# A change to a kernel

A Trainium2 kernel in raw Bass. Each change is traced through the code before it is run; then its result is given, and at the end why.

## The inputs

From the reference program:

~~~python
D_MODEL = 2048
BATCH = 1
SEQ = 256
DEPTH = 1
D_MIX = D_MODEL
D_LRU = D_MIX // 2
D_RWKV = D_MIX - D_LRU
LRU_HEADS = 8
LRU_HEAD_DIM = D_LRU // LRU_HEADS
CONV_WIDTH = 4
LRU_C = 8.0
RWKV_HEAD_DIM = 64
RWKV_HEADS = D_RWKV // RWKV_HEAD_DIM
DECAY_LORA = 64
AAA_LORA = 64
GATE_LORA = 160
RWKV_COLS = 3 * D_RWKV + DECAY_LORA + AAA_LORA + GATE_LORA
IN_COLS = 2 * D_LRU + RWKV_COLS
PEER_HEADS = 8
PEER_NKEYS = 128
PEER_EXPERTS = PEER_NKEYS * PEER_NKEYS
PEER_DQ = 256
PEER_DHALF = PEER_DQ // 2
PEER_TOPK = 16
PEER_BLOCK = 128
NORM_EPS = 1e-6
GN_EPS = 64e-5
kernel_name = "hybrid_rglru_rwkv7_peer"
~~~

The reference program's inputs, by name, type and shape:

~~~text
x: float32 [1, 256, 2048]
norm1_g: float32 [1, 2048]
w_in: float32 [1, 2048, 5408]
conv_w: float32 [1, 4, 1024]
conv_b: float32 [1, 1024]
lru_wa: float32 [1, 8, 128, 128]
lru_ba: float32 [1, 1024]
lru_wi: float32 [1, 8, 128, 128]
lru_bi: float32 [1, 1024]
lru_lambda: float32 [1, 1024]
rwkv_mu: float32 [1, 3360]
rwkv_w0: float32 [1, 1024]
rwkv_w2: float32 [1, 64, 1024]
rwkv_a0: float32 [1, 1024]
rwkv_a2: float32 [1, 64, 1024]
rwkv_g2: float32 [1, 160, 1024]
rwkv_k_k: float32 [1, 1024]
rwkv_k_a: float32 [1, 1024]
rwkv_r_k: float32 [1, 16, 64]
rwkv_lnx_w: float32 [1, 1024]
rwkv_lnx_b: float32 [1, 1024]
w_out: float32 [1, 2048, 2048]
norm2_g: float32 [1, 2048]
peer_wq: float32 [1, 2048, 2048]
peer_keys: float32 [1, 8, 2, 128, 128]
peer_u: float32 [1, 16384, 2048]
peer_v: float32 [1, 16384, 2048]
normf_g: float32 [2048]
~~~

## The kernel

This version passes the check below. Parts that the changes do not touch are left out, as marked.

~~~python
from contextlib import ExitStack
import numpy as np
import concourse.bass as bass
from concourse import mybir
F32 = mybir.dt.float32
F32R = mybir.dt.float32r
U32 = mybir.dt.uint32
BF16 = mybir.dt.bfloat16
ALU = mybir.AluOpType
ACT = mybir.ActivationFunctionType
AX_X = mybir.AxisListType.X
P = 128
SEQ = 256
NT2 = SEQ // P
D = 2048
KC = D // P
PIECE = 1024
D_LRU = 1024
CT = D_LRU // P
LORA_TILES = 3
GROUPS = 4
# ... lines 22 to 25 left out
NR = 5
# ... lines 27 to 38 left out
def w_in_order():
# ... lines 40 to 43 left out
    for g in range(1, GROUPS):
        order += group(g) + lru[3 * (g - 1):3 * g]
    return order + lru[9:]
ORDER = w_in_order()
N_IN = len(ORDER)
N_OUT = KC
N_Q = KC
# ... lines 51 to 53 left out
T_OUT = N_IN
T_Q = T_OUT + N_OUT
T_U = T_Q + N_Q
T_V = T_U + N_U
# ... lines 58 to 73 left out
N_GATHER = 6
V_RAWS, V_HIS = 4, 3
V_FIRST, V_EVERY = 10, 6
# ... lines 77 to 82 stand in the diff
RWKV_JOBS = ["zw", "za", "gate", "ss", "kb", "bsum", "vt", "bt", "kt",
             "m1_0", "m1_1", "m3_0", "m3_1", "m2_0", "m2_1"]
for _lv in range(1, 6):
    RWKV_JOBS += [f"y{_lv}_0", f"y{_lv}_1"]
    for _half in range(2):
        RWKV_JOBS += [f"{_kind}{_lv}_{_half}" for _kind in (("t", "tt") if _lv < 5 else ("tt",))]
RWKV_JOBS += ["r0", "yc0", "st0", "sa0", "r1", "st1", "sa1", "r2", "yc1", "st2", "sa2", "r3", "sa3"]
RWKV_JOBS += ["yt"]
def psum_plan():
# ... lines 92 to 95 left out
    for g in range(GROUPS):
# ... lines 97 to 106 left out
    for c in range(CT):
# ... lines 108 to 110 left out
    for t in range(N_Q):
        names.append(("tile", T_Q + t, (T_Q + t) % 2))
        names.append(("sub", t, 2 + t % 4))
    for t in range(N_U):
        names.append(("tile", T_U + t, t % NR))
# ... lines 116 to 119 left out
    for name, i, bank in names:
# ... lines 121 to 126 left out
    for (name, i), (bank, _) in PLAN.items():
# ... lines 128 to 132 left out
def hybrid_layer_kernel(nc, a, out):
    ctx = ExitStack()
    with ctx:
        sems = {}
        def sem(name):
            if name not in sems:
                sems[name] = ctx.enter_context(nc.semaphore(name))
            return sems[name]
# ... lines 141 to 150 left out
        lo = [at(f"lo{i}", [P, PIECE], F32R, raw_at + 4 * PIECE * i) for i in range(NR)]
        hi = [place(f"hi{i}", [P, PIECE], F32R) for i in range(NR)]
        hT_at = base[0]
        hT = place("hT", [P, 2, KC, SEQ], F32R)
        hT_hi, hT_lo = hT[:, 0], hT[:, 1]
# ... lines 156 to 162 left out
        xpad = at("xpad", [P, SEQ + 3], F32, idx_at + 1024)
        diag = [at(f"diag{i}", [P, P], F32, idx_at + o) for i, o in enumerate((448, 2080))]
        mshift_at = base[0]
        mshift = [place(f"mshift{i}", [P, 1 + SEQ]) for i in range(2)]
# ... lines 167 to 171 left out
        def ar(name, first, shape, dt=F32):
            assert first + int(np.prod(shape[1:])) * (2 if dt == BF16 else 4) // 4 <= ARENA_F, name
            return at(name, shape, dt, ARENA + 4 * first)
# ... lines 175 to 189 left out
        wai = nx("wai", [P, 2, CT, P])
        xc = nx("xc", [P, CT, SEQ])
        gate = nx("gate", [P, CT, SEQ])
        yR_hi = nx("yR_hi", [P, CT, SEQ], F32R)
# ... lines 194 to 199 stand in the diff
        inv_at = f[0]
        iP = nx("iP", [P, 2, SEQ])
        kk = nx("kk", [P, 2, SEQ])
# ... lines 203 to 241 left out
        TK = TOPK_TILE * SEQ
        qT = [ar(f"qT{i}", TK + i * SEQ, [P, SEQ]) for i in range(2)]
# ... lines 244 to 319 left out
        raw_in = [sem(f"raw_in{i}") for i in range(NR)]
        hi_done, lo_done, mm_done = sem("hi_done"), sem("lo_done"), sem("mm_done")
        block = ctx.enter_context(nc.Block())
        def col(name, i=0, n=1):
            first = COLS[name][0] + i
            return cols[:, first:first + n]
# ... lines 326 to 331 left out
        omu, oka, psp = idxT[:, 0, 0:27], idxT[:, 0, 32:40], idxT[:, 0, 40:48]
        sp = [idxT[:, 0, 48 + 8 * i:56 + 8 * i] for i in range(7)]
        def bank(name, i):
            return ps[:, PLAN[name, i][0]]
        def freed(name, i):
            return free[PLAN[name, i][0]]
        def wait_full(eng, name, i):
            b, n = PLAN[name, i]
            if name == "tile":
                eng.wait_ge(mm_done, 2 * i + 2)
            else:
                eng.wait_ge(full[b], FULLS[name, i])
        def wait_free(eng, name, i):
            b, n = PLAN[name, i]
            if n:
                eng.wait_ge(free[b], n)
        def wait_read(eng, name, i):
            b, n = PLAN[name, i]
            eng.wait_ge(free[b], n + 1)
        def wait_raw(eng, n, it=0, step=2 * NR):
            eng.wait_ge(raw_in[n % NR], it * (16 * step // NR) + 16 * (n // NR + 1))
        def wait_slot(eng, n, it=0, step=2 * NR):
            eng.wait_ge(mm_done, it * step + (n - NR + 1))
# ... lines 355 to 357 left out
        def dest(t):
            kind, c = ORDER[t]
            if kind == "lora":
                return lora[:, c]
            return rkv[(c // 2) % 2][:, "rkv".index(kind), c % 2]
        @block.sync
        def _(sync):
            xv = a["x"].rearrange("o (t p) d -> p (o t) d", p=P)
            for t in range(NT2):
                for q in range(2):
                    part = slice(PIECE * q, PIECE * q + PIECE)
                    sync.dma_start(x_sb[:, t, part], xv[:, t, part]).then_inc(sem(f"x_in{t}_{q}"), 16)
# ... lines 370 to 372 left out
            def load(n, src):
                if n >= NR:
                    sync.wait_ge(mm_done, n - NR + 1)
                sync.dma_start(raw[n % NR][:, :], src).then_inc(raw_in[n % NR], 16)
# ... lines 377 to 389 left out
            def load_v(k):
                i, half = k // 2, k % 2
                cols_v = slice(PIECE * half, PIECE * half + N_V_COLS[half])
                sync.wait_ge(mm_done, 2 * T_V + max(k - 2 * V_RAWS + 1, 0))
# ... lines 394 to 413 left out
            sync.wait_ge(mm_done, 2 * T_V - 4)
            for g in range(N_FIRST):
                load_one_i(g)
            sync.wait_ge(mm_done, 2 * T_V)
# ... lines 418 to 444 left out
        def _(pool):
            pool.wait_ge(mm_done, 2)
# ... lines 447 to 451 left out
            pool.wait_ge(mm_done, 6)
# ... lines 453 to 459 left out
            pool.wait_ge(mm_done, 12)
# ... lines 461 to 465 left out
            pool.wait_ge(sem("yR_lo"), GROUPS)
# ... lines 467 to 484 left out
            def cast_rows(c):
                if c < N_CAST:
                    pool.wait_ge(mm_done, 2 * T_V - 4 + c // 2)
# ... lines 488 to 539 left out
        def _(act):
            def mark(ins, name, value):
                ins.then_inc(sem(name), 1)
                act.wait_ge(sem(name), value)
            def hi_piece(n, it=0, step=2 * NR):
# ... lines 545 to 547 left out
                nc.scalar.activation(hi[n % NR][:, :], raw[n % NR][:, :], ACT.Copy).then_inc(hi_done, 1)
            def norm_root(i):
                act.wait_ge(sem("ssq_done"), i)
                nc.scalar.activation(sd, ssq, ACT.Sqrt, scale=1.0 / D, bias=eps_c).then_inc(
# ... lines 552 to 559 left out
            def turned_hi(job, gain):
                for j in range(8):
                    wait_full(act, job, j)
                    for c in range(2):
                        ins = nc.scalar.activation(hT_hi[:, 2 * j + c], bank(job, j)[
                            :, c * SEQ:(c + 1) * SEQ], ACT.Copy, scale=col(gain, 2 * j + c))
# ... lines 566 to 568 left out
            for t in range(NT2):
# ... lines 570 to 574 left out
                nc.scalar.activation(sd[:, t:t + 1], ssq[:, t:t + 1], ACT.Sqrt, scale=1.0 / D,
                                     bias=eps_c).then_inc(sem("row_root"), 1)
            hi_piece(0)
            hi_piece(1)
            act.wait_ge(sem("cols_in"), 16)
# ... lines 580 to 600 stand in the diff
                if t:
                    result(t - 1)
# ... lines 603 to 609 stand in the diff
                        sem("lora_act"), 1)
                if t == 6:
                    act.wait_ge(sem("lam_abs"), 1)
                    nc.scalar.activation(sp[1], sp[0], ACT.Exp, scale=-1.0).then_inc(sem("lam_exp"), 1)
                    act.wait_ge(sem("lam_u"), 1)
                    nc.scalar.activation(sp[3], sp[2], ACT.Ln).then_inc(sem("lam_ln"), 1)
            for g in range(GROUPS):
                marks = list(MARKS[g])
                def m(step):
                    if step in ROOM[g]:
                        tile(marks.pop(0))
# ... lines 621 to 623 left out
                for c in range(2):
                    ins = nc.scalar.activation(
                        w65[:, 4 * c:4 * c + 4, 1:65],
                        bank("zw", g)[:, c * SEQ:(c + 1) * SEQ].rearrange("p (k t) -> p k t", t=CHUNK),
                        ACT.Tanh, scale=0.5, bias=hw0[:, 2 * g + c:2 * g + c + 1])
                ins.then_inc(freed("zw", g), 1)
                wait_full(act, "za", g)
                for c in range(2):
                    ins = nc.scalar.activation(aT[:, c], bank("za", g)[:, c * SEQ:(c + 1) * SEQ],
                                               ACT.Tanh, scale=0.5, bias=ha0[:, 2 * g + c:2 * g + c + 1])
                ins.then_inc(freed("za", g), 1)
                wait_full(act, "gate", g)
                nc.scalar.activation(gT[:, :, :].rearrange("p c t -> p (c t)"), bank("gate", g),
                                     ACT.Copy).then_inc(freed("gate", g), 1)
                act.wait_ge(sem("scan_done"), g + 1)
                nc.scalar.activation(iP[:, :, :].rearrange("p c (k t) -> p (c k) t", t=CHUNK),
                                     P65[:, :, 1:65], ACT.Exp, scale=0.5 * EXPM).then_inc(
                    sem("ip_done"), 1)
                act.wait_ge(sem("ip_done"), g + 1)
                nc.scalar.activation(P65[:, :, :], P65[:, :, :], ACT.Exp, scale=-0.5 * EXPM).then_inc(
# ... lines 644 to 650 left out
                for name, dst in (("vt", Vt), ("bt", Bt), ("kt", Kt)):
                    wait_full(act, name, g)
                    nc.scalar.activation(dst[:, :, :, :].rearrange("p c k t -> p (c k t)"),
                                         bank(name, g), ACT.Copy).then_inc(freed(name, g), 1)
                m(4)
                for lv in range(1, 6):
                    for half in range(2):
                        for name, dst in (("t", Tm), ("tt", TT)):
# ... lines 659 to 662 left out
                            nc.scalar.activation(
                                dst[:, 4 * half:4 * half + 4].rearrange("p a b -> p (a b)"),
                                bank(job, g)[:, 0:4 * CHUNK], ACT.Copy).then_inc(freed(job, g), 1)
                for c in range(4):
                    rows = slice(64 * (c % 2), 64 * (c % 2) + 64)
                    wait_full(act, f"r{c}", g)
                    nc.scalar.activation(Rm[rows, :, :].rearrange("p a b -> p (a b)"),
                                         bank(f"r{c}", g)[rows, 0:256], ACT.Copy).then_inc(
# ... lines 671 to 679 left out
                nc.scalar.activation(yR_hi[:, 2 * g:2 * g + 2, :], yT[:, :, :], ACT.Copy).then_inc(
# ... lines 681 to 686 left out
            act.wait_ge(sem("yR_lo"), GROUPS)
            for c in range(CT):
# ... lines 689 to 691 left out
                nc.scalar.activation(li[:, c], bank("lru", c)[:, SEQ:2 * SEQ], ACT.Tanh, scale=0.5,
                                     bias=hbi[:, c:c + 1]).then_inc(freed("lru", c), 1)
# ... lines 694 to 709 left out
            for h in range(2):
                act.wait_ge(sem("yL_f32"), h + 1)
                nc.scalar.activation(lru_part(yL_hi, h), lru_part(lt, h), ACT.Copy).then_inc(
# ... lines 713 to 716 left out
            for t in range(NT2):
# ... lines 718 to 723 left out
                nc.scalar.activation(sd[:, t:t + 1], ssq[:, t:t + 1], ACT.Sqrt, scale=1.0 / D,
                                     bias=eps_c).then_inc(sem("row_root"), 1)
            turned_hi("x2", "g2")
            def scores_out(t):
                wait_full(act, "sub", t)
                nc.scalar.activation(sub[:, :, t, :], bank("sub", t)[:, 0:2 * P].rearrange(
                    "p (a b) -> p a b", a=2), ACT.Copy).then_inc(freed("sub", t), 1)
            for t in range(N_Q):
                hi_piece(2 * (T_Q + t) + 2)
                hi_piece(2 * (T_Q + t) + 3)
                if t >= 2:
# ... lines 735 to 741 stand in the diff
            def scores_in(i, part=slice(0, SEQ)):
                wait_full(act, "tile", T_U + i)
                nc.scalar.activation(Zq[:, i // 4, part, i % 4], bank("tile", T_U + i)[:, part],
                                     ACT.Copy).then_inc(sem("z_in"), 1)
            for i in range(N_U):
                if i < N_U - 1:
                    hi_piece(2 * (T_U + i) + 2)
                    hi_piece(2 * (T_U + i) + 3)
# ... lines 750 to 763 left out
                if i == U_FIRST:
                    for q in range(3):
                        wait_full(act, "idx", q)
                        nc.scalar.activation(idxT[:, q], bank("idx", q)[:, 0:SEQ], ACT.Copy).then_inc(
                            freed("idx", q), 1)
            def v_hi(k):
# ... lines 770 to 772 left out
                act.wait_ge(mm_done, 2 * T_V + max(k - 2 * V_HIS + 1, 0))
                nc.scalar.activation(vhi[i % V_HIS][:, cols_v], vraw[i % V_RAWS][:, cols_v],
                                     ACT.Copy).then_inc(hi_done, 1)
            def one_hot_jt(g):
                wait_jcast(act, g)
                if g < N_FIRST:
                    act.wait_ge(mm_done, 2 * T_V - 3 + g // 2)
                elif g < N_FIRST + 2:
                    act.wait_ge(mm_done, 2 * T_V)
# ... lines 782 to 788 left out
            def gates_in(g):
                act.wait_ge(sem("gates_made"), g + 1)
                nc.scalar.activation(
                    Zq[:, :, TOK4 * g:TOK4 * g + TOK4, :].rearrange(
                        "p q t k -> p q (t k)").rearrange("p q (k t) -> p q k t", k=4),
                    gate_bank(g).rearrange("p (t q k) -> p q k t", t=TOK4, k=4), ACT.Copy).then_inc(
                    sem("gates_placed"), 1)
            def weights_turned(t):
                act.wait_ge(sem("wT_out"), t + 1)
                nc.scalar.activation(wT[:, t], sum_bank(t)[:, 0:P], ACT.Copy).then_inc(
# ... lines 799 to 803 left out
            wait_read(act, "tile", T_U + N_U - 1)
            scores_in(N_U - 1, LAST_TOKENS[1])
            for s in range(N_TOK4 + S_LAG + 1):
                if s % 2 == 0 and N_FIRST <= s + 1 < N_TOK4:
                    one_hot_jt(s + 1)
                if s % 2 and 3 <= s <= N_TOK4 + 1:
                    b = (s - 3) // 2
                    act.wait_ge(sem("picks_summed"), 2 * b + 2)
                    nc.scalar.activation(wgt[:, 8 * b:8 * b + 8], wgt[:, 8 * b:8 * b + 8],
                                         ACT.Gelu_apprx_tanh).then_inc(sem("gelu_done"), 1)
# ... lines 814 to 821 left out
            def act_hi(q, part=slice(0, 4)):
                if q >= 2:
                    act.wait_ge(mm_done, 2 * T_V + 8 * (q - 1))
                nc.scalar.activation(
                    a_hi[q % 2][:, part, :].rearrange("p k (g t) -> p k g t", t=TOK4),
                    Zq[:, q].rearrange("p t k -> p (t k)").rearrange(
                        "p (g k t) -> p k g t", k=4, t=TOK4)[:, part], ACT.Copy).then_inc(
# ... lines 829 to 864 left out
        def _(dve):
# ... lines 866 to 871 left out
            def mark(ins, name, value):
                ins.then_inc(sem(name), 1)
                dve.wait_ge(sem(name), value)
            def out_of(ins, name, i):
                ins.then_inc(freed(name, i), 1)
                wait_read(dve, name, i)
            def lo_piece(n, it=0, step=2 * NR):
                dve.wait_ge(hi_done, it * step + (n + 1))
                V.tensor_tensor(lo[n % NR][:, :], raw[n % NR][:, :], hi[n % NR][:, :].bitcast(F32),
                                ALU.subtract).then_inc(lo_done, 1)
# ... lines 882 to 884 left out
            def stt(o, i0, s, i1, op0, op1):
                return V.scalar_tensor_tensor(out=o, in0=i0, scalar=s, in1=i1, op0=op0, op1=op1)
# ... lines 887 to 896 left out
            def turned_lo(job, gain):
                for j in range(8):
# ... lines 899 to 903 left out
                    ins.then_inc(freed(job, j), 1)
# ... lines 905 to 929 left out
            ts(omu, colr("mu"), -1.0, 1.0, ALU.mult, ALU.add)
# ... lines 931 to 936 left out
            mark(ins, "identb_done", 1)
            def result(t):
                kind, c = ORDER[t]
                if kind == "xb":
                    wait_read(dve, "tile", t)
                    link(ts(xc[:, c], xpad[:, 3:3 + SEQ], col("conv_w", 3 * CT + c), col("conv_b", c),
                            ALU.mult, ALU.add))
                    link(stt(xc[:, c], xpad[:, 2:2 + SEQ], col("conv_w", 2 * CT + c), xc[:, c],
                             ALU.mult, ALU.add))
                    link(stt(xc[:, c], xpad[:, 1:1 + SEQ], col("conv_w", CT + c), xc[:, c],
                             ALU.mult, ALU.add))
                    mark(stt(xc[:, c], xpad[:, 0:SEQ], col("conv_w", c), xc[:, c],
# ... lines 949 to 958 stand in the diff
                    result(t - 1)
            for t in range(9):
                tile(t)
                if t == 4:
                    dve.wait_ge(sem("lora_act"), 2)
                    mark(ts(lora[:, 1:3], lora[:, 1:3], 0.5, 0.5, ALU.mult, ALU.add), "lora_done", 1)
                if t == 6:
                    link(ts(sp[5], colr("lam"), -1.0, None, ALU.mult))
                    mark(V.tensor_tensor(sp[0], colr("lam"), sp[5], ALU.max), "lam_abs", 1)
                    dve.wait_ge(sem("lam_exp"), 1)
                    mark(ts(sp[2], sp[1], 1.0, None, ALU.add), "lam_u", 1)
# ... lines 970 to 975 left out
                    link(stt(sp[4], sp[5], 0.0, sp[4], ALU.max, ALU.add))
# ... lines 977 to 988 left out
            for g in range(GROUPS):
                marks = list(MARKS[g])
# ... lines 991 to 1010 left out
                mark(V.tensor_copy(sq[:, :, :].rearrange("p c (k i) -> p (c k) i", i=64),
# ... lines 1012 to 1020 left out
                for c in range(2):
                    ins = stt(rk[:, c], R[:, c], cg("r_k", c), k2[:, c], ALU.mult, ALU.mult)
                mark(ins, "rk_done", g + 1)
                m(2)
                wait_full(dve, "kb", g)
                out_of(V.tensor_tensor(kk[:, :, :].rearrange("p c t -> p (c t)"),
# ... lines 1027 to 1029 left out
                mark(V.tensor_tensor(bt[:, :, :], bb[:, :, :], iP[:, :, :], ALU.mult), "bk_done", g + 1)
                dve.wait_ge(sem("p_done"), g + 1)
                link(stt(ARt[:, 0].rearrange("p c (k t) -> p (c k) t", t=CHUNK),
                         kk[:, :, :].rearrange("p c (k t) -> p (c k) t", t=CHUNK), -1.0,
                         P65[:, :, 0:64], ALU.mult, ALU.mult))
                mark(V.tensor_tensor(ARt[:, 1].rearrange("p c (k t) -> p (c k) t", t=CHUNK),
                                     R.rearrange("p c (k t) -> p (c k) t", t=CHUNK),
                                     P65[:, :, 1:65], ALU.mult), "ar_done", g + 1)
                m(3)
# ... lines 1039 to 1044 stand in the diff
                    return V.tensor_tensor(
                        dst, bank(job, g).rearrange("p (n w q) -> p n w q", n=4, w=2),
                        mU.unsqueeze(1).broadcast_to([P, 4, 2, CHUNK]), ALU.mult)
                for par in range(2):
# ... lines 1049 to 1052 left out
                    out_of(masked(f"m1_{par}", L1[:, mine]), f"m1_{par}", g)
                    wait_full(dve, f"m3_{par}", g)
                    out_of(V.tensor_tensor(
                        Tm[:, mine, :], bank(f"m3_{par}", g)[:, 0:4 * CHUNK].rearrange(
                            "p (n q) -> p n q", n=4), mask_b(m0, 4), ALU.mult), f"m3_{par}", g)
                    V.tensor_tensor(Tm[:, mine, :], Tm[:, mine, :], mask_b(idc[:, :], 4), ALU.add)
                    mark(V.tensor_tensor(TT[:, mine, :], TT[:, mine, :], mask_b(idc[:, :], 4), ALU.add),
                         "first_inverse", 2 * g + par + 1)
# ... lines 1061 to 1067 stand in the diff
                        wait_full(dve, job, g)
                        out_of(V.tensor_tensor(Ym[:, 4 * half:4 * half + 4],
                                               bank(job, g)[:, 0:4 * CHUNK].rearrange(
                                                   "p (a q) -> p a q", a=4),
                                               mask_b(masks[:, 3 + lv], 4), ALU.mult), job, g)
                    if lv < 3:
                        lo_piece(2 * mid + 1 + lv)
                    if lv == 3:
                        result(mid - 1)
                for c in range(4):
# ... lines 1078 to 1084 left out
                    out_of(V.tensor_copy(SA[rows, c // 2].rearrange("p a b -> p (a b)"),
                                         bank(f"sa{c}", g)[rows, 0:256]), f"sa{c}", g)
                    if c < 3:
                        wait_full(dve, f"st{c}", g)
                        out_of(V.tensor_tensor(ST[(c + 1) % 2][:, :, :],
# ... lines 1090 to 1092 left out
                    if c % 2:
# ... lines 1094 to 1097 left out
                        link(V.tensor_reduce(gsum[:, t], yp, AX_X, ALU.add))
                        out_of(stt(yd, gsum[:, t].unsqueeze(2).broadcast_to([P, 4, 64]), -1.0 / 64, yp,
                                   ALU.mult, ALU.add), f"yc{t}", g)
                        link(V.tensor_tensor(ysq[:, :, :], yd, yd, ALU.mult))
                        mark(V.tensor_reduce(gvar[:, t], ysq[:, :, :], AX_X, ALU.add),
                             "gvar_done", 2 * g + t + 1)
                    m(6 + c)
                    if c == 2:
# ... lines 1106 to 1111 stand in the diff
                             cg("lnb", c), ALU.mult, ALU.add)
                out_of(ins, "yt", g)
                link(V.tensor_tensor(yT[:, :, :], yT[:, :, :], bon[:, :, :], ALU.add))
                mark(V.tensor_tensor(yT[:, :, :], yT[:, :, :], gT[:, :, :], ALU.mult), "y_f32", g + 1)
                dve.wait_ge(sem("yR_hi"), g + 1)
                mark(V.tensor_tensor(yR_lo[:, 2 * g:2 * g + 2, :], yT[:, :, :],
                                     yR_hi[:, 2 * g:2 * g + 2, :].bitcast(F32), ALU.subtract),
                     "yR_lo", g + 1)
            result(N_IN - 1)
# ... lines 1121 to 1124 left out
            for h in range(2):
                wait_read(dve, "lru", LRU_HALF[h][-1])
                link(stt(lru_part(li, h), lru_part(li, h), 1.0, lru_part(xc, h), ALU.add, ALU.mult))
            lo_out(4, 5)
            for h in range(2):
                dve.wait_ge(sem("la_lt_done"), h + 1)
                link(V.tensor_tensor(lru_part(lr, h), lru_part(la, h), lru_part(la, h), ALU.mult))
# ... lines 1132 to 1139 stand in the diff
                lo_out(8 + 2 * h, 8 + 2 * h)
                for c in LRU_HALF[h]:
                    link(V.tensor_tensor_scan(lr[:, c], la[:, c], li[:, c], 0.0, ALU.mult, ALU.add))
                    if c == LRU_HALF[h][1]:
                        lo_out(9 + 2 * h, 9 + 2 * h)
                mark(V.tensor_tensor(lru_part(lt, h), lru_part(lr, h), lru_part(gate, h), ALU.mult),
# ... lines 1146 to 1153 left out
            def add_rows(t, chunks):
                dve.wait_ge(mm_done, 2 * T_Q) if t else dve.wait_ge(sem("rows_out"), 1)
                for j in chunks:
                    xs = x2[:, t, j * 512:(j + 1) * 512]
                    V.tensor_tensor(xs, xs, bank("out", 4 * t + j), ALU.add).then_inc(
                        freed("out", 4 * t + j), 1)
            def norm_rows(t):
                dve.wait_ge(sem("squares_done"), 4 * t + 4)
                V.tensor_reduce(ssq[:, t:t + 1], ssq8[:, 4 * t:4 * t + 4], AX_X, ALU.add).then_inc(
# ... lines 1163 to 1167 left out
            add_rows(0, range(4))
            norm_rows(0)
            add_rows(1, range(4))
# ... lines 1171 to 1177 stand in the diff
            def u_lo(n):
                lo_piece(n)
# ... lines 1180 to 1187 stand in the diff
                        lambda: (link(V.match_replace(tmp, vals[:, 0:8], src, NEG)),
                                 link(V.max(vals[:, 8:16], tmp)),
                                 link(V.max_index(idx[:, 8:16], vals[:, 8:16], tmp)))]
# ... lines 1191 to 1208 left out
            for i in range(4):
                wait_read(dve, "sub", N_Q - 4 + i)
            steps = [step for t in range(NT2) for h in range(HEADS) for step in head_steps(h, t)]
            piece = 2 * T_U + 2
            while steps:
                u_lo(piece)
                for _ in range(1 + piece % 2):
                    if steps:
                        steps.pop(0)()
# ... lines 1218 to 1295 left out
            def v_lo(k):
# ... lines 1297 to 1299 left out
                V.tensor_tensor(vlo[i % V_RAWS][:, cols_v], vraw[i % V_RAWS][:, cols_v],
                                vhi[i % V_HIS][:, cols_v].bitcast(F32), ALU.subtract).then_inc(lo_done, 1)
            def one_hot_jt(g):
                wait_jcast(dve, g)
                if g < N_FIRST:
                    dve.wait_ge(mm_done, 2 * T_V - 3 + g // 2)
                elif g < N_FIRST + 2:
                    dve.wait_ge(mm_done, 2 * T_V)
# ... lines 1308 to 1311 left out
            def chosen(g):
                dve.wait_ge(sem("picks_out"), g + 1)
                wait_one_i(dve, g)
                pb = pick_bank(g).rearrange("p (t i) -> p t i", t=TOK4)
                V.tensor_tensor(pb, pb, one_i(g)[:, :, :], ALU.mult).then_inc(
# ... lines 1317 to 1375 left out
            def add_dense(t, j):
                dve.wait_ge(mm_done, 2 * (T_V + N_V) - 1 + t)
# ... lines 1378 to 1380 left out
            def row_sum(t):
                dve.wait_ge(sem("squares_done"), 8 + (5 if t == 0 else 8))
                V.tensor_reduce(ssq[:, t:t + 1], ssq8[:, 4 * t:4 * t + 4], AX_X, ALU.add).then_inc(
# ... lines 1384 to 1387 left out
            def scaled_out(t, xs, part):
                stt(xs, xs, rs[:, t:t + 1], gf[:, part], ALU.mult, ALU.mult).then_inc(
# ... lines 1390 to 1411 left out
        def _(pe):
            def mm(o, lhsT, rhs, start, stop):
                return nc.tensor.matmul(o, lhsT, rhs, start=start, stop=stop, skip_group_check=True)
            def project(n, o, turning=None):
                half = n % 2
                for k in range(8):
                    kc = 8 * half + k
# ... lines 1419 to 1427 stand in the diff
                if half == 0 and first == 0:
# ... lines 1429 to 1441 stand in the diff
                if 0 in pieces:
# ... lines 1443 to 1461 stand in the diff
                    for w, lhsT, s, e in ((hi[n % NR], ah, start, False), (lo[n % NR], ah, False, False),
                                          (hi[n % NR], al, False, stop)):
                        for j in range(2):
                            ins = mm(banks(t, j), lhsT, w[:, j * 512:(j + 1) * 512], s, e)
                ins.then_inc(mm_done, 1)
            def turn(i, job, rows):
                pe.wait_ge(sem("diag_done"), 2 * i + 2)
                for j in range(8):
                    wait_free(pe, job, j)
                    for c in range(2):
                        for t in range(NT2):
                            kc = 2 * j + c
                            ins = mm(bank(job, j)[:, c * SEQ + t * P:c * SEQ + (t + 1) * P],
                                     rows[:, t, kc * P:(kc + 1) * P], diag[t][:, :],
                                     c == 0 and t == 0, c == 1 and t == 1)
                    ins.then_inc(full[PLAN[job, j][0]], 1)
            for t in range(NT2):
                pe.wait_ge(sem("diag_done"), t + 1)
                for j in range(8):
                    if t == 0:
                        wait_free(pe, "x1", j)
                    for c in range(2):
                        kc = 2 * j + c
                        ins = mm(bank("x1", j)[:, c * SEQ + t * P:c * SEQ + (t + 1) * P],
                                 x_sb[:, t, kc * P:(kc + 1) * P], diag[t][:, :],
# ... lines 1487 to 1489 left out
            for t in range(9):
                tile(t, turning=None if t else "x1")
# ... lines 1492 to 1495 left out
            for g in range(GROUPS):
                marks = list(MARKS[g])
# ... lines 1498 to 1512 left out
                for c in range(2):
                    izw = mm(ozw[:, c * SEQ:(c + 1) * SEQ], wa2[0:64, chans(c)], lora[0:64, 0],
                             c == 0, c == 1)
                    iza = mm(oza[:, c * SEQ:(c + 1) * SEQ], wa2[64:128, chans(c)], lora[64:128, 0],
# ... lines 1517 to 1519 left out
                o = job("gate")
                for c in range(2):
                    for k in range(2):
                        ins = mm(o[:, c * SEQ:(c + 1) * SEQ], g2[:, k, chans(c)], lora[:, 1 + k],
                                 c == 0 and k == 0, c == 1 and k == 1)
                done(ins, "gate")
# ... lines 1526 to 1528 left out
                for c in range(2):
                    for t in range(NT2):
                        q = 2 * c + t
                        ins = mm(o[:, 2 * q:2 * q + 2], sq[:, c, t * P:(t + 1) * P], blk[:, 0:P:64],
# ... lines 1533 to 1537 left out
                for q in range(4):
                    ins = mm(o[:, q * P:(q + 1) * P],
                             sq[:, q // 2, (q % 2) * P:(q % 2 + 1) * P], ident[:, :], q == 0, q == 3)
                done(ins, "kb")
                m(3)
# ... lines 1543 to 1548 stand in the diff
                        pe.wait_ge(sem("bk_done"), g + 1)
                    for c in range(2):
                        for t in range(NT2):
# ... lines 1552 to 1558 left out
                def scores(kind, width, lhs, rhs):
                    outs = [job(f"{kind}_{par}") for par in range(2)]
                    for c in range(2):
                        for t in range(NT2):
                            for q in range(2):
# ... lines 1564 to 1567 left out
                                for par in range(2):
# ... lines 1569 to 1571 left out
                                    ins.append(mm(o, lhs(half_rows(par), c, tok),
                                                  rhs(half_rows(par), c, tok), first, last))
                    for par in range(2):
                        done(ins[par], f"{kind}_{par}")
# ... lines 1576 to 1578 left out
                mid = marks.pop(0)
                tile_part(mid, 0, 0, 8)
# ... lines 1581 to 1587 left out
                for lv in range(1, 6):
                    for half in range(2):
# ... lines 1590 to 1592 left out
                        if lv > 1:
                            wait_read(pe, f"t{lv - 1}_{half}", g)
# ... lines 1595 to 1603 left out
                    for half in range(2):
                        wait_read(pe, f"y{lv}_{half}", g)
                        if lv > 1:
                            wait_read(pe, f"tt{lv - 1}_{half}", g)
# ... lines 1608 to 1682 left out
            pe.wait_ge(sem("conv_done"), CT)
# ... lines 1684 to 1689 left out
            def out_piece(c, half):
# ... lines 1691 to 1698 left out
                else:
                    pe.wait_ge(sem("yL_lo"), 1 if c < CT + CT // 2 else 2)
                pe.wait_ge(lo_done, n + 1)
# ... lines 1702 to 1713 left out
            pe.wait_ge(lo_done, n_last + 2)
            for t in range(NT2):
# ... lines 1716 to 1723 left out
                ins.then_inc(mm_done, 2) if t else ins.then_inc(sem("rows_out"), 1)
            for t in range(NT2):
                pe.wait_ge(sem("diag_done"), NT2 + t + 1)
                for j in range(8):
                    if t == 0:
                        wait_free(pe, "x2", j)
                    for c in range(2):
                        kc = 2 * j + c
                        ins = mm(bank("x2", j)[:, c * SEQ + t * P:c * SEQ + (t + 1) * P],
                                 x2[:, t, kc * P:(kc + 1) * P], diag[t][:, :],
# ... lines 1734 to 1736 left out
            def key_scores(t):
                wait_free(pe, "sub", t)
                pe.wait_ge(sem("keys_in"), 16)
                wait_read(pe, "tile", T_Q + t)
                for tt in range(NT2):
                    ins = mm(bank("sub", t)[:, tt * P:(tt + 1) * P], qT[t % 2][:, tt * P:(tt + 1) * P],
                             keysT[:, t], tt == 0, tt == 1)
                ins.then_inc(full[PLAN["sub", t][0]], 1)
            for t in range(N_Q):
                tile(T_Q + t, turning=None if t else "x2")
                if t:
                    key_scores(t - 1)
            key_scores(N_Q - 1)
            for i in range(N_U):
                if i == U_FIRST:
                    pe.wait_ge(sem("sel_done"), 1)
                    for q in range(3):
                        wait_free(pe, "idx", q)
                        for t in range(NT2):
# ... lines 1756 to 1762 stand in the diff
                    pe.wait_ge(sem("picks_summed"), g - 2)
                for k in range(TOK4):
                    ins = mm(pick_bank(g)[:, k * P:(k + 1) * P], one_jt(g)[:, k],
                             Zq[:, :, TOK4 * g + k, :], k == 0, k == TOK4 - 1)
                ins.then_inc(sem("picks_out"), 1)
            def gates(g):
# ... lines 1769 to 1772 left out
                for k in range(TOK4):
                    ins = mm(gate_bank(g)[:, k * P:(k + 1) * P], oneJ[g % N_ONEJ][:, k],
# ... lines 1775 to 1781 left out
            for i in range(N_U - NR, N_U):
                wait_read(pe, "tile", T_U + i)
            for s in range(N_TOK4 + S_LAG):
                if TOK4 * s == LAST_TOKENS[1].start:
                    b, n = PLAN["tile", T_U + N_U - 1]
# ... lines 1787 to 1804 left out
            for i in range(N_V - 1):
                pe.wait_ge(sem("alo_done"), i + 1 if i < 4 else 4 + i // 4)
                for half in range(2):
                    pe.wait_ge(lo_done, 2 * (T_V + i) + half + 1)
                    for t in range(NT2):
                        ins = dense(i, t, range(2 * half, 2 + half))
                    ins.then_inc(mm_done, 1)
            pe.wait_ge(lo_done, 2 * (T_V + N_V))
            for t in range(NT2):
                dense(N_V - 1, t, range(3)).then_inc(mm_done, 1)
# ... lines 1815 to 1837 left out
def kernel(**inputs):
# ... lines 1839 to 1845 left out
    for t, (kind, c) in enumerate(ORDER):
# ... lines 1847 to 1866 left out
    for name, arr in arrays.items():
        arr = np.ascontiguousarray(arr)
        fed[f"in_{name}"] = arr
        aps[name] = nc.dram_tensor(f"in_{name}", arr.shape, _mybir.dt.from_np(arr.dtype),
                                   kind="ExternalInput").ap()
# ... lines 1872 to 1875 left out
~~~

## The check

Each version is built for the chip and then run in the instruction-level simulator with its race detector on. The run must end, and the outputs must be finite and agree with the reference within bounds. A version can fail by a data race, a semaphore race, a deadlock, NaN or inf, wrong values, a read of memory that it has not written, or a refusal by the build. The simulator fills memory that was never written with NaN and refuses most reads of bytes that still belong to an earlier tile.

## Change 1, to the kernel above

~~~diff
--- before.py
+++ after.py
@@ -77,6 +77,7 @@
 N_ONEJ, N_ONEI, N_ONEG = 4, 10, 4
 N_FIRST, N_CAST = 4, 4
 PICKS = HEADS * TOPK
+RESULTS = [sum(kind != "xb" for kind, _ in ORDER[:t]) for t in range(N_IN + 1)]
 SHIFTED = [t for t, (kind, _) in enumerate(ORDER) if kind in ("lora", "r", "k", "v")]
 MU = {t: {"r": 0, "k": CT, "v": 2 * CT, "lora": 3 * CT}[ORDER[t][0]] + ORDER[t][1] for t in SHIFTED}
 MARKS = [range(9, 18), range(18, 27), range(27, 36), range(36, N_IN)]
@@ -194,6 +195,7 @@
         yR_lo = nx("yR_lo", [P, CT, SEQ], F32R)
         rkv = [nx(f"rkv{i}", [P, 3, 2, SEQ]) for i in range(2)]
         lora = nx("lora", [P, 3, SEQ])
+        zt = [ar(f"zt{i}", 31000 + SEQ * i, [P, SEQ]) for i in range(2)]
         group_at = f[0]
         w65 = nx("w65", [P, 8, 65])
         aT = nx("aT", [P, 2, SEQ])
@@ -580,21 +582,17 @@
             turned_hi("x1", "g1")
             def result(t):
                 kind, c = ORDER[t]
-                wait_full(act, "tile", t)
-                pb = bank("tile", t)[:, 0:SEQ]
-                if kind == "xb":
-                    if c:
-                        act.wait_ge(sem("conv_done"), c)
-                    nc.scalar.activation(xpad[:, 3:3 + SEQ], pb, ACT.Copy).then_inc(freed("tile", t), 1)
-                elif kind == "gate":
-                    nc.scalar.activation(gate[:, c], pb, ACT.Gelu_apprx_tanh).then_inc(
-                        freed("tile", t), 1)
-                else:
+                if kind == "gate":
+                    wait_read(act, "tile", t)
+                    nc.scalar.activation(gate[:, c], zt[t % 2][:, :], ACT.Gelu_apprx_tanh).then_inc(
+                        sem("result_in"), 1)
+                elif kind != "xb":
                     q = SHIFTED.index(t)
+                    wait_read(act, "tile", t)
                     if q >= 2:
-                        wait_read(act, "tile", SHIFTED[q - 2])
-                    nc.scalar.activation(mshift[q % 2][:, 1:1 + SEQ], pb, ACT.Copy,
-                                         scale=col("mu", MU[t])).then_inc(sem("mu_done"), 1)
+                        act.wait_ge(sem("shifted_done"), q - 1)
+                    nc.scalar.activation(mshift[q % 2][:, 1:1 + SEQ], zt[t % 2][:, :], ACT.Copy,
+                                         scale=col("mu", MU[t])).then_inc(sem("result_in"), 1)
             def tile(t):
                 hi_piece(2 * t + 2)
                 hi_piece(2 * t + 3)
@@ -603,7 +601,7 @@
             for t in range(9):
                 tile(t)
                 if t == 3:
-                    wait_read(act, "tile", 2)
+                    act.wait_ge(sem("shifted_done"), 3)
                     nc.scalar.activation(lora[0:64, 0], lora[0:64, 0], ACT.Tanh).then_inc(
                         sem("lora_act"), 1)
                     nc.scalar.activation(lora[:, 1:3], lora[:, 1:3], ACT.Tanh, scale=0.5).then_inc(
@@ -735,7 +733,7 @@
                     scores_out(t - 2)
                 wait_full(act, "tile", T_Q + t)
                 nc.scalar.activation(qT[t % 2][:, :], bank("tile", T_Q + t)[:, 0:SEQ], ACT.Copy).then_inc(
-                    freed("tile", T_Q + t), 1)
+                    sem("z_in"), 1)
             scores_out(N_Q - 2)
             scores_out(N_Q - 1)
             act.wait_ge(sem("x2_out"), 16)
@@ -949,10 +947,19 @@
                              ALU.mult, ALU.add), "conv_done", c + 1)
                 elif kind != "gate":
                     q = SHIFTED.index(t)
-                    dve.wait_ge(sem("mu_done"), q + 1)
-                    out_of(stt(dest(t), bank("tile", t)[:, 0:SEQ], omu[:, MU[t]:MU[t] + 1],
-                               mshift[q % 2][:, 0:SEQ], ALU.mult, ALU.add), "tile", t)
+                    dve.wait_ge(sem("result_in"), RESULTS[t + 1])
+                    mark(stt(dest(t), zt[t % 2][:, :], omu[:, MU[t]:MU[t] + 1],
+                             mshift[q % 2][:, 0:SEQ], ALU.mult, ALU.add), "shifted_done", q + 1)
+            def add_halves(t):
+                wait_full(dve, "tile", t)
+                if RESULTS[max(t - 1, 0)]:
+                    dve.wait_ge(sem("result_in"), RESULTS[t - 1])
+                z = xpad[:, 3:3 + SEQ] if ORDER[t][0] == "xb" else zt[t % 2][:, :]
+                V.tensor_reduce(z, bank("tile", t).rearrange("p (a t) -> p t a", a=2), AX_X,
+                                ALU.add).then_inc(freed("tile", t), 1)
             def tile(t):
+                if t:
+                    add_halves(t - 1)
                 lo_piece(2 * t + 2)
                 lo_piece(2 * t + 3)
                 if t:
@@ -1039,6 +1046,8 @@
                 wait_full(dve, "bsum", g)
                 out_of(V.tensor_tensor(bon[:, :, :].rearrange("p c t -> p (c t)"), bank("bsum", g),
                                        Vv.rearrange("p c t -> p (c t)"), ALU.mult), "bsum", g)
+                mid = marks.pop(0)
+                add_halves(mid - 1)
                 def mask_b(mask, n):
                     return mask.unsqueeze(1).broadcast_to([P, n, CHUNK])
                 def masked(job, dst):
@@ -1061,7 +1070,6 @@
                 for par in range(2):
                     wait_full(dve, f"m2_{par}", g)
                     out_of(masked(f"m2_{par}", L2[:, 4 * par:4 * par + 4]), f"m2_{par}", g)
-                mid = marks.pop(0)
                 for lv in range(1, 6):
                     for half in range(2):
                         job = f"y{lv}_{half}"
@@ -1106,6 +1114,8 @@
                         unit_rows(g, 0)
                 unit_rows(g, 1)
                 dve.sem_inc(sem("y_rows_done"), 1)
+                if g == GROUPS - 1:
+                    add_halves(N_IN - 1)
                 wait_full(dve, "yt", g)
                 for c in range(2):
                     ins = ts(yT[:, c], bank("yt", g)[:, c * SEQ:(c + 1) * SEQ], cg("lnw", c),
@@ -1132,8 +1142,7 @@
                 mark(stt(lru_part(lt, h), lru_part(lr, h), 1.0, lru_part(lt, h), ALU.add, ALU.mult),
                      "om_done", h + 1)
                 lo_out(6 + h, 6 + h)
-            for c in range(CT):
-                wait_read(dve, "tile", ORDER.index(("gate", c)))
+            dve.wait_ge(sem("result_in"), RESULTS[N_IN])
             for h in range(2):
                 dve.wait_ge(sem("om_root"), h + 1)
                 link(stt(lru_part(li, h), lru_part(li, h), 0.5, lru_part(lt, h), ALU.mult, ALU.mult))
@@ -1171,7 +1180,7 @@
             norm_rows(1)
             turned_lo("x2", "g2")
             def z_add(i, part=slice(0, SEQ), n=0):
-                dve.wait_ge(sem("z_in"), i + n + 1)
+                dve.wait_ge(sem("z_in"), N_Q + i + n + 1)
                 lo_part = slice(SEQ + part.start, SEQ + part.stop)
                 V.tensor_tensor(Zq[:, i // 4, part, i % 4], bank("tile", T_U + i)[:, lo_part],
                                 Zq[:, i // 4, part, i % 4], ALU.add).then_inc(freed("tile", T_U + i), 1)
@@ -1180,8 +1189,15 @@
                 i = n // 2 - T_U - 3
                 if n % 2 and i >= 0:
                     z_add(i)
+            def q_add(t):
+                dve.wait_ge(sem("z_in"), t + 1)
+                V.tensor_tensor(qT[t % 2][:, :], bank("tile", T_Q + t)[:, SEQ:2 * SEQ], qT[t % 2][:, :],
+                                ALU.add).then_inc(freed("tile", T_Q + t), 1)
             for n in range(2 * T_Q + 2, 2 * T_U + 2):
                 lo_piece(n)
+                if n % 2 and n // 2 - T_Q >= 2:
+                    q_add(n // 2 - T_Q - 2)
+            q_add(N_Q - 1)
             def top16(vals, idx, src, tmp):
                 return [lambda: (link(V.max(vals[:, 0:8], src)),
                                  link(V.max_index(idx[:, 0:8], vals[:, 0:8], src))),
@@ -1419,9 +1435,9 @@
                     if turning and kc % 2 == 0:
                         wait_read(pe, turning, kc // 2)
                     wh, wl = (w[n % NR][:, k * P:(k + 1) * P] for w in (hi, lo))
-                    mm(o, wh, hT_hi[:, kc], half == 0 and k == 0, False)
-                    mm(o, wh, hT_lo[:, kc], False, False)
-                    ins = mm(o, wl, hT_hi[:, kc], False, half == 1 and k == 7)
+                    mm(o.rearrange("p (a t) -> p a t", a=2), wh, hT[:, :, kc], half == 0 and k == 0,
+                       False)
+                    ins = mm(o[:, 0:SEQ], wl, hT_hi[:, kc], False, half == 1 and k == 7)
                 ins.then_inc(mm_done, 1)
             def tile_part(t, half, first, last):
                 n = 2 * t + half
@@ -1429,13 +1445,12 @@
                     wait_free(pe, "tile", t)
                 if first == 0:
                     pe.wait_ge(lo_done, n + 1)
-                o = bank("tile", t)[:, 0:SEQ]
+                o = bank("tile", t)
                 for k in range(first, last):
                     kc = 8 * half + k
                     wh, wl = (w[n % NR][:, k * P:(k + 1) * P] for w in (hi, lo))
-                    mm(o, wh, hT_hi[:, kc], kc == 0, False)
-                    mm(o, wh, hT_lo[:, kc], False, False)
-                    ins = mm(o, wl, hT_hi[:, kc], False, kc == 15)
+                    mm(o.rearrange("p (a t) -> p a t", a=2), wh, hT[:, :, kc], kc == 0, False)
+                    ins = mm(o[:, 0:SEQ], wl, hT_hi[:, kc], False, kc == 15)
                 if last == 8:
                     ins.then_inc(mm_done, 1)
             def tile(t, turning=None, pieces=(0, 1)):
@@ -1443,19 +1458,7 @@
                     wait_free(pe, "tile", t)
                 for n in (2 * t + q for q in pieces):
                     pe.wait_ge(lo_done, n + 1)
-                    project(n, bank("tile", t)[:, 0:SEQ], turning)
-            def wide_tile(t):
-                wait_free(pe, "tile", t)
-                for half in range(2):
-                    n = 2 * t + half
-                    pe.wait_ge(lo_done, n + 1)
-                    for k in range(8):
-                        kc = 8 * half + k
-                        wh, wl = (w[n % NR][:, k * P:(k + 1) * P] for w in (hi, lo))
-                        mm(bank("tile", t).rearrange("p (a t) -> p a t", a=2), wh, hT[:, :, kc],
-                           kc == 0, False)
-                        ins = mm(bank("tile", t)[:, 0:SEQ], wl, hT_hi[:, kc], False, kc == KC - 1)
-                    ins.then_inc(mm_done, 1)
+                    project(n, bank("tile", t), turning)
             def rows_out(n, act_hi, act_lo, banks, start, stop):
                 for t in range(NT2):
                     ah, al = (x[:, t * P:(t + 1) * P] for x in (act_hi, act_lo))
@@ -1543,6 +1546,7 @@
                 o = job("bsum")
                 pe.wait_ge(sem("rk_done"), g + 1)
                 done(mm(o, blk, rk[:, :, :].rearrange("p c t -> p (c t)"), True, True), "bsum")
+                pe.wait_ge(sem("shifted_done"), LORA_TILES + 6 * (g + 1))
                 for name, src in (("vt", vv), ("bt", bt), ("kt", kt)):
                     o = job(name)
                     if name == "bt":
@@ -1756,7 +1760,7 @@
                             ins = nc.tensor.transpose(bank("idx", q)[:, t * P:(t + 1) * P], sel[:, t, q],
                                                       ident[:, :])
                         ins.then_inc(full[PLAN["idx", q][0]], 1)
-                wide_tile(T_U + i)
+                tile(T_U + i)
             def picks(g):
                 pe.wait_ge(sem(f"oneJT_made{g % 2}"), g // 2 + 1)
                 if g >= 3:
~~~

### Trace

1. The hunks, in order.
 - `RESULTS`: prefix counts of non-xb tiles.
 - `zt`: two [P, 256] F32 buffers at arena words 31000 and 31256.
 - ACT `result`: reads `zt` rather than PSUM, raises `result_in`, and drops its xb branch and its frees.
 - ACT at t == 3: waits on `shifted_done`.
 - ACT Q tiles: raise `z_in` instead of the bank's free.
 - DVE `result`: reads `zt` and marks `shifted_done`.
 - New `add_halves`, called in `tile`, at `mid`, and at the end of the last group.
 - DVE wait for the gates: now `result_in`.
 - `z_add`: offset by `N_Q`. New `q_add`.
 - PE `project`, `tile_part`, `tile`: a 512-column bank with hi and lo in one matmul. `wide_tile` is removed.
 - PE: new `shifted_done` wait before vt.

2. Is the wide matmul sound? `mm(o.rearrange("p (a t) -> p a t", a=2), wh, hT[:, :, kc], ...)` streams 2 × 256 = 512 columns into one 2 KiB bank, exactly the output limit. The start flag stands on kc 0 only, and that matmul writes both halves. Later `wl` matmuls add to columns 0..255 without a start. The Trainium skill's PSUM page says a first matmul clears the whole bank's bits on the written quadrants, so both halves begin overwritten. The sum of the halves is wh·hi + wl·hi + wh·lo, the old sum. The removed `wide_tile` used the same operands, and `tile` does its `wait_free` under `if 0 in pieces`.

3. Is `add_halves` legal? The input is one PSUM bank viewed as [P, 256, 2] with strides 1 and 256, reduced over X. The output is [P, 256] F32 in SBUF. VectorE may read PSUM, and there is only one PSUM tensor input. `wait_full` asks for mm_done ≥ 2t+2, which is both halves of tile t.

4. Can `zt[t % 2]` be overwritten early? Tile 0: RESULTS[0] = 0, no wait. Tile 1: also 0, first use of zt[1]. Tile 2 reuses zt[0] and waits for RESULTS[1] = 1, ACT's read of tile 0. In general tile t+2 waits for RESULTS[t+1], which includes tile t if it is not xb. DVE's own read in `result(t)` is in `tile(t+1)` and `mark` waits for it, while `add_halves(t+2)` comes in `tile(t+3)`. Closed.

5. Who writes before ACT reads? ACT does `wait_read(act, "tile", t)`, and the only increment for that tenancy is `add_halves`' `.then_inc(freed("tile", t), 1)`. The stt in DVE waits `result_in` ≥ RESULTS[t+1], reached only after ACT's t-th result, so its read of `zt` follows its own write as well. `result_in` is raised by ACT alone, in tile order.

6. Does xb lose a guard? The old ACT wait on `conv_done` is gone. The xpad writer is now DVE itself. `result(t-1)` waits for the bank's free, its chain is linked, and it ends in `mark(..., "conv_done", c + 1)`, which waits. The next xb sum comes a tile later, after that mark. Around `mid`, `add_halves(mid-1)` follows `result(mid-2)` from the preceding tile, so xpad is idle.

7. mshift: ACT for q ≥ 2 waits `shifted_done` ≥ q-1. The stt of index q-2 raises it to exactly q-1. For q = 2 that is 1, the stt of q = 0. Correct.

8. Bank free now precedes the stt. Who relied on free to know that `lora` or `rkv` was written? ACT at t == 3 was one; it now waits for 3, and tiles 0..2 are lora. DVE's `result(2)` needs RESULTS[3] = 3, supplied by ACT's `result(2)` just before, so there is no cycle. PE's vt read of vv is another. It now waits for 3 + 6(g+1): 9 for g = 0, tiles 0..8, whose last result lies in DVE's tile 9. For g = 1, 15 is met by tiles 9..14 during group 0. For g = 3 it is 27, the total. All are reachable before vt. Pool and other unseen readers are in left-out lines.

9. Does moving `mid = marks.pop(0)` change the tile order on DVE? The four left-out lines stand in the `par` loop before `m1`. ACT has a printed `m(4)` after the kt copy and no printed mid of its own, which fits step 4 being mid there. The printed DVE steps resume at 6. Nothing printed pops a mark between the two places.

10. Deadlock in the first phase? `add_halves(t-1)` comes before lo pieces 2t+2 and 2t+3. PE's tile t-1 needs pieces 2t-2 and 2t-1, made in DVE's `tile(t-2)`. Its bank is an earlier tenant's, already freed. At mid, PE's tile mid-1 is before bsum. ACT's `result(mid-1)` waits for `add_halves(mid-1)`, which DVE issues after bsum and before the masks; DVE's wait for hi pieces 2mid+2 comes only at lv 1. In the last group `add_halves(42)` comes after `y_rows_done`, so PE's yt is not held by it. `result(42)` is later.

11. Q phase. ACT at t = 0 and t = 1 raises z_in to 1 and 2. DVE at n = 2·T_Q+5 does q_add(0), after lo pieces 4 and 5, whose hi pieces ACT makes in t = 1 before its tile wait. PE runs tile 0, tile 1, key_scores(0) (needs q_add(0)), then tile 2 on the bank that q_add(0) freed. ACT at t = 2 makes pieces 6 and 7 first, then scores_out(0). Piece 7 loads after mm_done 2·T_Q+3, inside tile 1. Last: n = 2·T_U+1 gives q_add(14), then q_add(15) with z_in 16. Each of 0..15 occurs once.

12. qT reuse: ACT writes qT[t % 2] after `scores_out(t - 2)`, hence after key_scores(t-2), which followed q_add(t-2). DVE's PSUM read waits for ACT's copy, so the two never meet in the bank. `z_add` waits N_Q + i + n + 1, continuing from 16.

13. Gates: ACT writes `gate[:, c]` and raises `result_in`; DVE waits RESULTS[N_IN], all of them. That replaces a loop of eight waits with one stronger one.

14. Space: `zt` ends at word 31512, and `ar` asserts that against ARENA_F. Whether another live tensor lies there depends on left-out offsets, so no collision can be shown.

15. Forecast: no fault follows from the printed lines. The riskiest new access is the reuse of `zt[t % 2]`, closed by `dve.wait_ge(sem("result_in"), RESULTS[t - 1])`. What remains is the fixed arena place and unseen waiters on tile frees or `z_in`. A pass is expected.

Verdict before the run: it passes the check (chance of passing: 79 in 100).

### Result

The version passed the check.

## Why change 1 passed

A near version failed with a data race:

~~~text
RaceCondition: Single-core race (core 0)
READ(qT0_138) without proper synchronization with prior op WRITE(qT0_138) which is DVE instruction #669, but this READ is only synchronized with DVE instructions through #663.
Prior Instruction I-8301 : DVE TensorTensor wait:S[z_in]>=15 out=[dt.float32@qT0_138_set:[[256, 128], [1, 256]]] in=[dt.float32@ps_set+768:[[4096, 128], [1, 256]], dt.float32@qT0_138_set:[[256, 128], [1, 256]]] op=AluOpType.add  update:S[bank_free1]++1
[cut]
~~~

From that version to this one:

~~~diff
--- before.py
+++ after.py
@@ -1198,5 +1198,4 @@
                 if n % 2 and n // 2 - T_Q >= 2:
                     q_add(n // 2 - T_Q - 2)
-            q_add(N_Q - 2)
             q_add(N_Q - 1)
             def top16(vals, idx, src, tmp):
~~~

The Q tiles are where the change could most easily break. ACT still copies only columns 0..255 into `qT[t % 2]`, and `q_add` must now add columns 256..511 once per tile and then free the bank. With N_Q = 16, the loop `for n in range(2 * T_Q + 2, 2 * T_U + 2)` ends at n = 2·T_U + 1 and so already calls `q_add(14)`. Only `q_add(N_Q - 1)` is left.

The near version also had `q_add(N_Q - 2)`, a second `q_add(14)` right behind the first. The message fits tile 14: `z_in>=15`, qT0, and ps+768, the upper half of bank 1. It does not name the reader. Likely it is the second add's own read of qT0: a PE read behind the bank's free would already be ordered after the first `q_add(14)`, yet the stated order reaches only #663.

The rule comes from the Trainium skill's VectorE page and the message agrees: the DRAIN does not make a same-engine read-after-write safe. `q_add` uses neither `link` nor `mark`.

In the passing version neighbouring adds alternate qT buffers, and PE reads only after the bank's free. By the code, a second add would also count columns 256..511, the `hT_lo` part, twice and free bank 1 once too often; the message shows neither.

On a chip. No chip run of this version is shown, and a pass in the simulator leaves that open.

The trace in hindsight. The forecast was right. Step 11 decided it: it ran the loop to n = 2·T_U+1, found q_add(14) there and q_add(15) after it, and counted "Each of 0..15 occurs once", which is the property the near version broke. Step 12 closed the reuse of `qT`. Steps 8, 9 and 14 rested partly on left-out lines: unseen readers, the order around mid, and the arena neighbours of `zt`. The pass settles these for the simulator: no collision at words 31000 to 31512 and no unseen waiter was reported.

To carry over. When a loop with a lag does an in-place add and a tail call finishes it, run the loop to its last index and check that each tile is added exactly once; with no wait or drain between the two adds, a repeat is an unordered read-after-write on the same engine, and here an extra free as well.
